# A change to a kernel

A Trainium2 kernel in raw Bass. Each change is traced through the code before it is run; then its result is given, and at the end why.

## The inputs

From the reference program:

~~~python
D_MODEL = 1024
BATCH = 1
SEQ = 256
DEPTH = 1
HEAD_DIM = 64
D_MIX = D_MODEL
N_HEADS_A = (D_MIX // 2) // HEAD_DIM
N_KV_A = 2
N_HEADS_B = (D_MIX // 2) // HEAD_DIM
DILATED_CONFIGS = ((128, 1), (512, 4), (2048, 16))
Q_BLOCK = 128
GRID_W = 64
ROPE_THETA = 10000.0
D_FF = 2816
EPS = 1e-6
NEG_INF = -1e30
A_Q = N_HEADS_A * HEAD_DIM
A_KV = N_KV_A * HEAD_DIM
B_QKV = N_HEADS_B * HEAD_DIM
QKV_COLS = A_Q + 2 * A_KV + 3 * B_QKV
QKV_SPLITS = (A_Q, A_Q + A_KV, A_Q + 2 * A_KV, A_Q + 2 * A_KV + B_QKV, A_Q + 2 * A_KV + 2 * B_QKV)
DEPTH_2 = 2
RG_WIDTH = 512
RG_HEADS = 8
RG_HEAD_DIM = RG_WIDTH // RG_HEADS
RG_CONV = 4
RG_C = 8.0
SB_HEADS = 8
SB_HEAD_DIM = 64
SB_WIDTH = SB_HEADS * SB_HEAD_DIM
SB_QBLOCK = 128
AB_IN = 2 * RG_WIDTH + 3 * SB_WIDTH
AB_MIX = RG_WIDTH + SB_WIDTH
S5_WIDTH = 512
S5_GROUP = 16
S5_GROUPS = S5_WIDTH // S5_GROUP
S5_STATE = 64
MOBA_HEADS = 4
MOBA_HEAD_DIM = 128
MOBA_WIDTH = MOBA_HEADS * MOBA_HEAD_DIM
MOBA_BLOCK = 256
MOBA_TOPK = 3
def setup_inputs(seed=0):
    out = dict(first_inputs(seed))
    for name, value in second_inputs(seed + 1).items():
        if name != "x":
            out[name + "_2"] = value
    return out
def setup_inputs(seed=0):
    import zlib
    import numpy as np
    out = dict(_drawn_inputs(seed))
    spreads = {}
    factors = {'ffn1_post_g': 3.761,
     'mix_post_g': 3.157,
     'q_norm_g': 5.809,
     'k_norm_g': 5.641,
     'ffn2_pre_g': 5.547,
     'ffn2_post_g': 7.597,
     'ab_norm_2': 8.0,
     'ab_conv_b_2': 4.82,
     'ab_gate_a_b_2': 29.134,
     'ab_gate_x_b_2': 24.065,
     'cd_norm_2': 124.736,
     'cd_lam_re_2': 64.0,
     'cd_lam_im_2': 37.76,
     'cd_log_dt_2': 45.064,
     'cd_b_re_2': 53.344,
     'cd_b_im_2': 51.032,
     'cd_c_re_2': 54.144,
     'cd_c_im_2': 52.552,
     'cd_glu_b_2': 200.0,
     'ffn_norm_2': 21.382,
     'final_norm_2': 192.588}
    for name, (base, spread) in spreads.items():
        noise = np.random.default_rng([zlib.crc32(name.encode()), seed]).standard_normal(out[name].shape)
        drawn = base * np.exp(spread * noise) if base else spread * noise
        out[name] = __import__('jax').numpy.asarray(drawn.astype(out[name].dtype))
    for name, factor in factors.items():
        out[name] = (out[name] * factor).astype(out[name].dtype)
    return out
~~~

## The kernel

This version passes the check below. Parts that the changes do not touch are left out, as marked.

~~~python
from contextlib import ExitStack
import math
import numpy as np
import concourse.bass as bass
from concourse import mybir
F32 = mybir.dt.float32
F32R = mybir.dt.float32r
ACT = mybir.ActivationFunctionType
ALU = mybir.AluOpType
AX = mybir.AxisListType
P = 128
SEQ = 256
TT = SEQ // P
D = 1024
KC = D // P
FF = 2816
FCH = FF // P
HD = 64
EPS = 1e-6
NEG = -1e30
GU = 2 * KC * P
N_NORM = 7
S5_TILES = 16
TWO_PI = 2 * math.pi
S5_T = 4
S5_C = SEQ // S5_T
C1 = 6.28125
C2 = 0.0019350051879882812
C3 = TWO_PI - C1 - C2
MAGIC = 1.5 * 2.0 ** 23
ROPE_THETA = 10000.0
GRID_W = 64
COL_GAIN = 0
COL_CONV = COL_GAIN + N_NORM * KC
COL_CONVB = COL_CONV + 16
COL_BA = COL_CONVB + 4
COL_BX = COL_BA + 4
COL_LAM = COL_BX + 4
COL_DSKIP = COL_LAM + 4
COL_GLUB = COL_DSKIP + 4
COL_LR = COL_GLUB + 4
COL_LI = COL_LR + S5_TILES
COL_LDT = COL_LI + S5_TILES
COL_SEL = COL_LDT + S5_TILES
COL_HALFPI = COL_SEL + 2
COL_EPS = COL_HALFPI + 1
N_COLS = COL_EPS + 2
MIX_IN = (9, 10, 8)
MIX_OUT = 4
PAIRS = 8
ORDER0 = (2, 0, 1, 3, 5, 7, 4, 6, 8)
# ... lines 52 to 58 stand in the diff
    return sum(min(max((i if g == f else FCH) - first, 0), end - first) for g in range(f + 1) for first, end in BOTH[g])
ROPES = (2, 0, 1, 3, 5, 4, 6)
ROPE_AT = (0, 1, 2, 3, 4, 6, 7)
def out_half(m, j):
    return (j + (m == 2)) % 2
STICK_Z = (4, 6, 2, 4)
STICK_R = (6, 2, 4, 2)
STICK_OUT = (6, 7, 4, 5)
STREAM = [("ffn", 0), ("mix", 0), ("ffn", 1), ("mix", 1), ("ffn", 2), ("mix", 2), ("ffn", 3)]
def part_base(kind, n):
    at = 0
    for k, m in STREAM:
        if (k, m) == (kind, n):
            return at
        at += FCH if k == "ffn" else MIX_IN[m] + MIX_OUT
    return at
FFN_ITEM = [part_base("ffn", n) for n in range(4)]
MIX_ITEM = [part_base("mix", n) for n in range(3)]
N_ITEMS = FFN_ITEM[3] + FCH
def stored_at(item):
    for m, order in enumerate((ORDER0, ORDER1, ORDER2)):
        if 0 <= item - MIX_ITEM[m] < len(order):
            return MIX_ITEM[m] + order[item - MIX_ITEM[m]]
    return item
UNITS = [sum(MIX_IN[:m]) + MIX_OUT * m for m in range(4)]
class Step:
    def __init__(self, sem):
        self.sem, self.count = sem, 0
    def mark(self, instruction):
        self.count += 1
        instruction.then_inc(self.sem, 1)
    def done(self, engine):
        engine.wait_ge(self.sem, self.count)
def build(nc, a):
    with ExitStack() as ctx:
        def sb(name, shape, dtype=F32):
            return ctx.enter_context(nc.sbuf_tensor(name, shape, dtype))
        def sem(name):
            return ctx.enter_context(nc.semaphore(name))
        x = sb("x", [P, TT, D])
        hT_both = sb("hT", [P, KC, 2, SEQ], F32R)
        hT = [hT_both[:, :, part, :] for part in range(2)]
        gu_raw = sb("gu_raw", [P, 2, GU])
        dn_raw = sb("dn_raw", [P, 2, D])
        gu = [sb("gu_" + part, [P, 2, GU], F32R) for part in ("high", "low")]
        dn = [sb("dn_" + part, [P, 2, D], F32R) for part in ("high", "low")]
        act_s = [sb("act_" + part, [P, 2, SEQ], F32R) for part in ("high", "low")]
        ffn_s = sb("ffn_s", [P, 4, SEQ])
        sil_s, prod_s = ffn_s[:, 0:2, :], ffn_s[:, 2:4, :]
        gpost = sb("gpost", [P, 2, D])
        ident = sb("ident", [P, P])
        cols = sb("cols", [P, N_COLS])
        s5in = sb("s5in", [P, 6 * SEQ])
        s5c = s5in[:, 0:5 * SEQ].rearrange("p (k n) -> p k n", k=5)
        trow = s5in[:, 5 * SEQ:]
        bb_tail = sb("bb", [P, 2, 4 * P])
        small = sb("small", [P, 352])
        stat = sb("stat", [P, 20, 4])
        TABLES = 11008
        chw = sb("chw", [P, 8, SEQ])[:, :, :]
        scratch = sb("scratch", [P, TABLES + 2 * S5_TILES * SEQ])
        ps = ctx.enter_context(nc.psum_tensor("ps", [P, 8 * 512], F32))
        def bank(i, n=1):
            return ps[:, i * 512:(i + n) * 512]
        at, limit = [0], [TABLES + 2 * S5_TILES * SEQ]
        def take(n):
            at[0] += n
            assert at[0] <= limit[0], at[0]
            return scratch[:, at[0] - n:at[0]]
# ... lines 128 to 171 left out
        after = at[0]
# ... lines 173 to 192 left out
        after = at[0]
# ... lines 194 to 210 left out
        s = {n: sem(n) for n in [
# ... lines 212 to 215 left out
            "gate_scaled", "gate_sum", "up_sum", "gate_rest", "up_rest", "gelu_done", "vfree",
            "gu_high", "gu_split", "dn_high", "dn_split",
            "gate_ready", "up_ready", "silu_ready", "prod_done", "act_high", "act_ready", "down_done",
# ... lines 219 to 234 left out
        def during(i, r):
            if r is None:
                return (lambda c: c + i), (lambda c: loaded(c + i))
            return (lambda c: r * 2 + (c + i)), (lambda c: r * 16 + loaded(c + i))
        PASSES = ((0, 0), (0, 1), (1, 0))
        def wait_used(engine, g):
            for f in range(4):
                if FFN_ITEM[f] <= g < FFN_ITEM[f] + FCH:
                    engine.wait_ge(s["up_ready"], FCH * f + g - FFN_ITEM[f] + 1)
# ... lines 244 to 246 left out
        def wait_bank(engine, p, k):
            n = p // 2
            if p % 2 == 0:
                engine.wait_ge(*((s["ffn_bank"], 3 * n + k + 1) if k < 3 else (s["down_done"], FCH * (n + 1))))
# ... lines 251 to 292 left out
        def chunk_done(n, c):
            return KC * n + (c if n in (1, 3) else c // 2 * 2 + 1) + 1
        block = ctx.enter_context(nc.Block())
        @block.sync
        def _(sp_):
# ... lines 298 to 309 left out
                        u, c = first_out + (g - first_out) // 2 * 2, out_half(m, g - first_out) * 1024
                        sp_.dma_start(gu_raw[:, slot, :].rearrange("p (u n) -> p u n", u=2),
                                      a["wgu"][u:u + 2, :, c:c + 1024].rearrange("u p n -> p u n")) \
                           .then_inc(gu_loaded[slot], 16)
                        return
                sp_.dma_start(gu_raw[:, slot, :], a["wgu"][stored_at(g) if isinstance(g, int) else g]).then_inc(gu_loaded[slot], 16)
            def load_dn(d, slot, guard=True):
                if guard:
                    sp_.wait_ge(s["dn_split"], d - 1)
                sp_.dma_start(dn_raw[:, slot, :], a["wdn"][d]).then_inc(dn_loaded[slot], 16)
            for g in range(1, 4):
                if g == 2:
                    for d in range(2):
                        load_dn(d, d, guard=False)
                load_gu(g, g % 2, guard=g >= 2)
            for kind, n in STREAM:
                if kind == "ffn":
                    base, d0 = FFN_ITEM[n], FCH * n
                    load_dn(d0 + 2, d0 % 2)
                    whole = (FCH - 4 if n == 0 else min(FCH - 2, N_ITEMS - 4 - base)) // 2
                    with sp_.Fori(0, whole) as r:
                        for h in range(2):
                            load_gu(r * 2 + (base + h + 4), (base + h) % 2)
                            load_dn(r * 2 + (d0 + h + 3), (d0 + h + 3) % 2)
                    for i in range(2 * whole, FCH):
                        if base + i + 4 < N_ITEMS:
                            load_gu(base + i + 4, (base + i) % 2)
                        if i <= FCH - 2 and d0 + i + 3 < 4 * FCH:
                            load_dn(d0 + i + 3, (d0 + i + 3) % 2)
                else:
                    for g in range(MIX_ITEM[n] + 4, MIX_ITEM[n] + MIX_IN[n] + MIX_OUT + 4):
                        load_gu(g, g % 2)
            for name, value, t, half in (("final_dve", 1, 0, 1), ("final_pool", 1, 0, 0), ("final_dve", 2, 1, 0)):
                hs = slice(half * 512, half * 512 + 512)
                sp_.wait_ge(s[name], value)
                sp_.dma_start(a["out"][:, t, hs], postw[:, t, hs]).then_inc(s["out_stored"], 16)
            sp_.wait_ge(s["out_stored"], 16 * 2 * TT)
        @block.tensor
        def _(pe):
            def transposes(n, t, h):
                for c in range(4 * h, 4 * h + 4):
                    if c % 4 == 0 and n == 0:
                        pe.wait_ge(s["x_loaded%d" % h], 16)
                    elif c % 4 == 0:
                        wait_x(pe, n - 1, 2 * t + h)
                    i = nc.tensor.transpose(chunk(n, c)[:, t * P:(t + 1) * P], x[:, t, c * P:(c + 1) * P],
                                            ident[:, :])
                    if t == 1:
                        i.then_inc(s["hT_psum"], 1)
            def fill(n, b):
                for _ in range(n):
                    nc.tensor.matmul(bank(b)[:, SEQ:SEQ + P], ident[:, :], ident[:, :], start=True, stop=True)
            def broadcast_rinv(k, b):
                pe.wait_ge(s["rinv_ready"], TT * (0, 2, 3, 4, 5, 6)[k] + TT)
                for t in range(TT):
                    i = nc.tensor.matmul(bank(b)[:, t * P:(t + 1) * P],
                                         st["rinv"][:, t:t + 1].broadcast_to([P, P]), ident[:, :],
                                         start=True, stop=True)
                i.then_inc(s["rB_psum"], 1)
            def wait_hT(n, k):
                pe.wait_ge(s["hT_low"], KC * n + k + 1)
            def gate_up(h, sl, item, G, both=False, first=None, between=None):
                if first == 0:
                    pe.wait_ge(s["first_low"], 4)
                else:
                    pe.wait_ge(s["gu_split"], item + 1)
                if not isinstance(G, int) or G >= 2:
                    pe.wait_ge(s["prod_done"], G - 1)
                for w in range(2):
# ... lines 379 to 384 stand in the diff
                            nc.tensor.matmul(out, gu[0][:, sl, o:o + P],
                                             hT_both[:, k, :, :].rearrange("p a s -> p (a s)"),
                                             start=k == 0, stop=False)
                        for k in range(KC):
                            o = (w * KC + k) * P
                            i = nc.tensor.matmul(out[:, 0:SEQ], gu[1][:, sl, o:o + P], hT[0][:, k, :],
                                                 start=False, stop=k == KC - 1)
                    for k in range(0 if both else KC):
                        if between is not None and (w, k) == (1, 0):
                            between()
                        o = (w * KC + k) * P
                        for pw_, px in PASSES:
                            i = nc.tensor.matmul(out[:, 0:SEQ], gu[pw_][:, sl, o:o + P], hT[px][:, k, :],
                                                 start=(pw_, px, k) == (0, 0, 0),
                                                 stop=(pw_, px, k) == (1, 0, KC - 1))
                    i.then_inc(s["gate_ready" if w == 0 else "up_ready"], 1)
            def gate_up_first(sl, item, G, n, after_two):
                if n > 0:
                    pe.wait_ge(s["gu_split"], item + 1)
                    pe.wait_ge(s["prod_done"], G)
                for k in range(KC):
                    if k == (2 if n else 1):
                        after_two()
                    if n == 0 and k % 2 == 0:
                        pe.wait_ge(*((s["first_low"], k // 2 + 1) if k < 6 else (s["gu_split"], 1)))
# ... lines 410 to 419 stand in the diff
                pe.wait_ge(s["dn_split"], G + 1)
                pe.wait_ge(s["act_ready"], G + 1)
                for t in range(TT):
                    for half in range(2):
                        for px, pw_ in PASSES:
                            i = nc.tensor.matmul(bank(2 * t + half), act_s[px][:, h, t * P:(t + 1) * P],
                                                 dn[pw_][:, h, half * 512:half * 512 + 512],
                                                 start=False, stop=(px, pw_) == (1, 0))
                        i.then_inc(s["ffn_bank" if (t, half) != (1, 1) else "down_done"], 1)
            def down(h, G, start=False):
                pe.wait_ge(s["dn_split"], G + 1)
                pe.wait_ge(s["act_ready"], G + 1)
                for t in range(TT):
                    for px, pw_ in PASSES:
                        for half in range(2):
                            i = nc.tensor.matmul(bank(2 * t + half), act_s[px][:, h, t * P:(t + 1) * P],
                                                 dn[pw_][:, h, half * 512:half * 512 + 512],
                                                 start=start and (px, pw_) == (0, 0), stop=False)
                i.then_inc(s["down_done"], 1)
# ... lines 439 to 448 stand in the diff
                            gate_up(h, (base + h) % 2, r * 2 + (base + h), r * 2 + (G0 + h), both_at(f, first))
                            down(1 - h, r * 2 + (G0 + h - 1))
                down_last(1, G0 + FCH - 1)
            def project(m, v, feature, halves=range(2)):
                item = MIX_ITEM[m] + v
                sl = item % 2
                pe.wait_ge(s["gu_split"], item + 1)
                if v >= 2:
                    wait_unit(pe, m, 0 if v < 4 else v - 2)
                for h in halves:
                    for k in range(KC):
                        for pw_, px in PASSES:
                            wk = gu[pw_][:, sl, k * SEQ:(k + 1) * SEQ]
                            cut_ = slice(h * P, (h + 1) * P)
                            lhsT, rhs = ((wk[:, cut_], hT[px][:, k, :]) if feature
                                         else (hT[px][:, k, cut_], wk))
                            i = nc.tensor.matmul(unit_bank(v)[:, h * SEQ:(h + 1) * SEQ], lhsT, rhs,
                                                 start=(pw_, px, k) == (0, 0, 0),
                                                 stop=(pw_, px, k) == (1, 0, KC - 1))
                if h == 1:
                    i.then_inc(s["proj_done"], 1)
            def project_first(m, n, feature, after_three):
                item = MIX_ITEM[m]
                sl = item % 2
                pe.wait_ge(s["gu_split"], item + 1)
                for k in range(KC):
                    wait_hT(n, k)
                    if k == 3:
                        after_three()
                    for h in range(2):
                        for pw_, px in PASSES:
                            wk = gu[pw_][:, sl, k * SEQ:(k + 1) * SEQ]
                            cut_ = slice(h * P, (h + 1) * P)
                            lhsT, rhs = ((wk[:, cut_], hT[px][:, k, :]) if feature
                                         else (hT[px][:, k, cut_], wk))
                            i = nc.tensor.matmul(unit_bank(0)[:, h * SEQ:(h + 1) * SEQ], lhsT, rhs,
                                                 start=(pw_, px, k) == (0, 0, 0),
                                                 stop=(pw_, px, k) == (1, 0, KC - 1))
                i.then_inc(s["proj_done"], 1)
            def rest_of_x(n):
                transposes(n, 0, 1)
                transposes(n, 1, 1)
            def rope_transposes(k):
                pe.wait_ge(s["rop_ready"], k + 1)
                if k:
                    pe.wait_ge(s["ropT_evac"], k)
                w = rope_heads(ROPES[k]) * HD
                for c in range(w // P):
                    for t in range(TT):
                        i = nc.tensor.transpose(bank(2)[:, c * SEQ + t * P:c * SEQ + (t + 1) * P],
                                                rop[:, k % 2, t * w + c * P:t * w + (c + 1) * P], ident[:, :])
                i.then_inc(s["ropT_psum"], 1)
            def pair_scores(p):
                pe.wait_ge(s["ropT_evac"], (2, 2, 3, 3, 5, 5, 7, 7)[p])
                if p:
                    pe.wait_ge(s["p_ready" if p <= PAIRS // 2 else "max_ready"], p)
                c = p % 4
                for t in range(TT):
                    for e in range(2):
                        half = slice(64 * e, 64 * e + 64)
                        q, k = (qT[0], kTA[half, :]) if p < PAIRS // 2 else (qT[1], kTB[half, c, :])
                        i = nc.tensor.matmul(bank(4 + e)[:, t * SEQ:(t + 1) * SEQ],
                                             q[half, c, t * P:(t + 1) * P], k, start=True, stop=True)
                i.then_inc(s["s_ready"], 1)
            def pair_transposes(p):
                pe.wait_ge(s["pn_ready"], p + 1)
                if p:
                    pe.wait_ge(s["pt_ready"], p)
                for e in range(2):
# ... lines 518 to 539 left out
            def out_unit(m, j, t, ks, ready):
# ... lines 541 to 544 left out
                for k in ks:
                    pe.wait_ge(*ready(k))
                    for pw_, px in PASSES:
                        both = gu[pw_][:, item % 2, :].rearrange("p (u k n) -> p k u n", u=2, k=4)[:, k - own]
                        i = nc.tensor.matmul(out, oT[px][:, k, t * P:(t + 1) * P], both,
                                             start=(pw_, px, k) == (0, 0, own) and j % 2 == 0,
                                             stop=(pw_, px, k) == (1, 0, own + 3) and j % 2 == 1)
# ... lines 552 to 583 left out
            for _ in range(10):
                nc.tensor.matmul(bank(0)[:, 0:P], prod_s[:, 0, 0:P], prod_s[:, 0, 0:P], start=True, stop=True)
# ... lines 586 to 751 left out
            for c in range(4):
                for first in (True, False):
                    for part in range(2):
                        for q in range(4):
                            j = 4 * c + q
                            rhs = (c_raw[:, part, j, :] if first
                                   else cc(part, j // 8)[:, j % 8, 0:S5_T - 1, :].rearrange("p k m -> p (k m)"))
                            a0 = c * P + (0 if first else 32)
                            i = nc.tensor.matmul(bank(6)[32 * q:32 * q + 32, a0:a0 + (32 if first else 96)],
# ... lines 761 to 830 left out
            own, heads = range(4), range(4, KC)
# ... lines 832 to 839 left out
        def _(act):
# ... lines 841 to 857 left out
                step.done(act)
                nc.scalar.activation(lam["e"], lam["e"], ACT.Exp, scale=-1.0).then_inc(s["lam_e"], 1)
            def gu_high(g):
                if g >= 2:
                    wait_used(act, g - 2)
                act.wait_ge(gu_loaded[g % 2], loaded(g))
                nc.scalar.activation(gu[0][:, g % 2, :], gu_raw[:, g % 2, :], ACT.Copy) \
                  .then_inc(s["gu_high"], 1)
            def gu_high_half(g, w):
                wait_used(act, g - 2)
                act.wait_ge(gu_loaded[g % 2], loaded(g))
                ws = slice(w * 1024, w * 1024 + 1024)
                nc.scalar.activation(gu[0][:, g % 2, ws], gu_raw[:, g % 2, ws], ACT.Copy) \
                  .then_inc(s["half_high" if w == 0 else "gu_high"], 1)
            def dn_high_first(f):
                act.wait_ge(dn_loaded[0], loaded(FCH * f))
                nc.scalar.activation(dn[0][:, 0, :], dn_raw[:, 0, :], ACT.Copy).then_inc(s["dn_high"], 1)
            def warm_sqrt():
                step.mark(nc.scalar.activation(st["warm"][:, 0:1], col(COL_HALFPI), ACT.Sqrt))
                step.done(act)
            def norm(n, tiles=range(TT)):
                for t in tiles:
                    if n == 0:
                        act.wait_ge(s["x_loaded%d" % t], 16)
                    else:
                        for half in range(2):
                            wait_x(act, n - 1, 2 * t + half)
                    nc.scalar.activation(postw[:, t, :], x[:, t, :], ACT.Square,
                                         accum_out=st["ss"][:, t:t + 1]).then_inc(s["sq_done"], 1)
                    act.wait_ge(s["sq_done"], TT * n + t + 1)
                    nc.scalar.activation(st["std"][:, t:t + 1], st["ss"][:, t:t + 1], ACT.Sqrt,
                                         scale=1.0 / D, bias=col(COL_EPS)).then_inc(s["std_ready"], 1)
            def norm_last():
                for k in range(3):
                    t, half = k // 2, k % 2
                    wait_x(act, 6, k)
                    nc.scalar.activation(squares[:, k, :], x[:, t, half * 512:half * 512 + 512], ACT.Square,
                                         accum_out=st["ss"][:, k:k + 1]).then_inc(s["sq_done"], 1)
                    act.wait_ge(s["sq_done"], TT * N_NORM + k + 1)
                    if half == 0:
                        step.mark(nc.scalar.activation(st["mean0"][:, t:t + 1], st["ss"][:, k:k + 1],
                                                       ACT.Identity, scale=1.0 / D, bias=col(COL_EPS)))
                        step.done(act)
                    if k:
                        if k == 2:
                            act.wait_ge(s["final_square"], 1)
                        nc.scalar.activation(st["std"][:, t:t + 1], st["ss"][:, 2 * t + 1:2 * t + 2], ACT.Sqrt,
                                             scale=1.0 / D, bias=st["mean0"][:, t:t + 1]) \
                          .then_inc(s["std_ready"], 1)
                act.wait_ge(s["rinv_ready"], TT * N_NORM + TT)
                act.wait_ge(s["final_gain"], 2)
                nc.scalar.activation(postw[:, 1, 512:], postw[:, 1, 512:], ACT.Copy,
                                     scale=st["rinv"][:, 1:2]).then_inc(s["final_act"], 1)
                act.wait_ge(s["final_act"], 1)
                act.dma_start(a["out"][:, 1, 512:], postw[:, 1, 512:]).then_inc(s["out_stored"], 16)
            def norm_out(n, chunks=range(KC)):
                for c in chunks:
                    act.wait_ge(s["hT_psum"], chunk_done(n, c))
                    nc.scalar.activation(hT[0][:, c, :], chunk(n, c), ACT.Copy, scale=col(COL_GAIN + n * KC + c)) \
                      .then_inc(s["hT_high"], 1)
            def ffn(f, side={}):
                base, G0 = FFN_ITEM[f], FCH * f
                def step_of(i, r=None, at=0):
                    both = both_at(f, at)
                    plain, arrived = during(i, r)
                    h, static = i % 2, r is None
                    sl = (base + i) % 2
                    late = static and i == 0 and f > 0
                    def silu():
# ... lines 927 to 942 stand in the diff
                        nc.scalar.activation(gu[0][:, sl, 0:GU // 2], gu_raw[:, sl, 0:GU // 2], ACT.Copy) \
                          .then_inc(s["last_half"], 1)
                        act.wait_ge(s["up_ready"], plain(G0 + 1))
                        nc.scalar.activation(gu[0][:, sl, GU // 2:], gu_raw[:, sl, GU // 2:], ACT.Copy) \
                          .then_inc(s["gu_high"], 1)
                    elif not static or base + i + 2 < N_ITEMS:
                        act.wait_ge(gu_loaded[sl], arrived(base + 2))
                        act.wait_ge(s["up_ready"], plain(G0 + 1))
                        nc.scalar.activation(gu[0][:, sl, :], gu_raw[:, sl, :], ACT.Copy) \
                          .then_inc(s["gu_high"], 1)
                    if late:
                        silu()
                    if not static or i < FCH - 1:
                        act.wait_ge(dn_loaded[1 - h], arrived(G0 + 1))
                        if not static or G0 + i > 0:
                            act.wait_ge(s["down_done"], plain(G0))
                        nc.scalar.activation(dn[0][:, 1 - h, :], dn_raw[:, 1 - h, :], ACT.Copy) \
                          .then_inc(s["dn_high"], 1)
                step_of(0)
                step_of(1)
                first = 2
                for i in range(2, FCH, 2):
                    if both_at(f, i) != both_at(f, i - 2) and i > first:
                        with act.Fori(first // 2, i // 2) as r:
                            for h in range(2):
                                step_of(h, r, first)
                        first = i
                    if i < FCH - 2 and not (side.keys() & {i, i + 1}):
                        continue
                    if i > first:
                        with act.Fori(first // 2, i // 2) as r:
                            for h in range(2):
                                step_of(h, r, first)
                    for k in (i, i + 1):
                        step_of(k, None, i)
                        if k in side:
                            side[k]()
                    first = i + 2
            def evacuate(m, v, dst):
                act.wait_ge(s["proj_done"], UNITS[m] + v + 1)
                for t in range(TT):
                    i = nc.scalar.activation(dst[:, t, :], bank(v % 2)[:, t * SEQ:(t + 1) * SEQ], ACT.Copy,
                                             scale=st["rinv"][:, t:t + 1])
                i.then_inc(s["proj_free"], 1)
            def out_high(m, u):
                gu_high(MIX_ITEM[m] + MIX_IN[m] + u + 2)
            def post_ffn(p):
                for t in range(TT):
                    wait_bank(act, p, 2 * t + 1)
                    act.wait_ge(s["gained"], 4 * p + t + 1)
                    nc.scalar.activation(squares[:, 2 * t:2 * t + 2, :].rearrange("p k n -> p (k n)"), bank(2 * t, 2),
                                         ACT.Square, scale=st["rinv"][:, t:t + 1],
                                         accum_out=st["pss"][:, t:t + 1]).then_inc(s["psq_done"], 1)
                    act.wait_ge(s["psq_done"], 3 * p + t + 1)
                    nc.scalar.activation(st["pstd"][:, t:t + 1], st["pss"][:, t:t + 1], ACT.Sqrt,
                                         scale=4.0 / D, bias=col(COL_EPS + 1)).then_inc(s["pstd_ready"], 1)
            def post_mix_square(k):
                t, first = k // 2, k % 2 == 0
                wait_bank(act, 1, k)
                nc.scalar.activation(squares[:, k, :], bank(k), ACT.Square,
                                     accum_out=st["pss"][:, k:k + 1]).then_inc(s["psq_done"], 1)
                act.wait_ge(s["psq_done"], 2 + (0, 2, 1, 3)[k] + 1)
                if first:
                    step.mark(nc.scalar.activation(st["pmean0"][:, t:t + 1], st["pss"][:, k:k + 1], ACT.Identity,
                                                   scale=1.0 / D, bias=col(COL_EPS)))
                    step.done(act)
                else:
                    nc.scalar.activation(st["pstd"][:, t:t + 1], st["pss"][:, k:k + 1], ACT.Sqrt, scale=1.0 / D,
                                         bias=st["pmean0"][:, t:t + 1]).then_inc(s["pstd_ready"], 1)
# ... lines 1012 to 1018 left out
            def head_pT_out(m):
# ... lines 1020 to 1022 left out
                nc.scalar.activation(pT[m], bank(4 + m % 2), ACT.Copy).then_inc(s["pt_ready"], 1)
            def head_high(m):
                act.wait_ge(s["v_done"], PAIRS + m + 1)
                nc.scalar.activation(oT[0][:, 4 + m, :], head_bank(m), ACT.Copy).then_inc(s["o_high"], 1)
# ... lines 1027 to 1029 left out
            for k in range(4):
# ... lines 1031 to 1033 left out
                nc.scalar.activation(by_gate(gu[0])[:, :, ks], by_gate(gu_raw)[:, :, ks], ACT.Copy) \
# ... lines 1035 to 1037 left out
            for w, done in enumerate(("first_high", "gu_high")):
                nc.scalar.activation(gu[0][:, 1, w * 1024:w * 1024 + 1024], gu_raw[:, 1, w * 1024:w * 1024 + 1024],
                                     ACT.Copy).then_inc(s[done], 1)
# ... lines 1041 to 1049 left out
            norm_out(1, range(4, KC))
            norm(1, (1,))
            def rope_in_out(k):
                act.wait_ge(s["ropT_psum"], k + 1)
                n = rope_heads(ROPES[k]) // 2
                nc.scalar.activation(rope_dst(ROPES[k]), bank(2)[:, 0:n * SEQ]
                                     .rearrange("p (c q) -> p c q", q=SEQ), ACT.Copy) \
                  .then_inc(s["ropT_evac"], 1)
            def rope_raw(k):
# ... lines 1059 to 1066 left out
                for t in range(TT):
                    if r == 2:
                        nc.scalar.activation(vA[:, t, :], src[:, t, P:2 * P], ACT.Copy,
                                             scale=st["rinv"][:, t:t + 1])
                    i = nc.scalar.activation(raw[:, k % 2, t * w:(t + 1) * w], src[:, t, 0:w], ACT.Copy,
# ... lines 1072 to 1077 left out
            def values_in(v):
                act.wait_ge(s["proj_done"], v + 1)
                c = 0 if v == 5 else SEQ
                for t in range(TT):
                    i = nc.scalar.activation(vB[:, t, c:c + SEQ], bank(v % 2)[:, t * SEQ:(t + 1) * SEQ], ACT.Copy,
# ... lines 1083 to 1097 left out
            def pair_pT_out(p):
# ... lines 1099 to 1101 left out
                nc.scalar.activation(pair_pT[:, p % 2, :], bank(6, 2), ACT.Copy).then_inc(s["pt_ready"], 1)
            def pair_high(p):
                act.wait_ge(s["v_done"], p + 1)
                nc.scalar.activation(oT[0][:, p, :], pair_bank(p)[:, 0:SEQ], ACT.Copy).then_inc(s["o_high"], 1)
# ... lines 1106 to 1168 left out
            norm_out(2, range(4, KC))
# ... lines 1170 to 1197 left out
            ffn(1, {2: s5_coefficients, 4: stick_constants, FCH - 4: lambda: trig_tables(0), FCH - 3: lambda: trig_tables(1)})
# ... lines 1199 to 1202 left out
            norm_out(3, range(4, KC))
# ... lines 1204 to 1216 left out
            def stick_high(b):
                act.wait_ge(s["sbo_psum"], b + 1)
                nc.scalar.activation(oT[0][:, 4 + b, :], bank(STICK_OUT[b])[:, 0:SEQ], ACT.Copy) \
# ... lines 1220 to 1270 left out
            for c in range(4):
                act.wait_ge(s["rg_y"], c + 1)
                nc.scalar.activation(oT[0][:, c, :], xc[:, c, :], ACT.Copy).then_inc(s["rg_high"], 1)
# ... lines 1274 to 1285 left out
            norm_out(4, range(4, KC))
# ... lines 1287 to 1299 left out
            nc.scalar.activation(chw[:, 4:8, :], bank(4, 2), ACT.Copy).then_inc(s["bT_ready"], 1)
            next_high2(1)
            act.wait_ge(s["lag_psum"], 1)
            nc.scalar.activation(lag.rearrange("p c l m -> p (c l m)"), bank(6), ACT.Copy).then_inc(s["lag_ready"], 1)
# ... lines 1304 to 1337 left out
            for c in range(4):
                act.wait_ge(s["s5_y"], c + 1)
                nc.scalar.activation(oT[0][:, c, :].rearrange("p (s b) -> p s b", b=S5_T), in_time(yT[:, c, :]),
                                     ACT.Copy).then_inc(s["s5_high"], 1)
# ... lines 1342 to 1347 left out
            norm_out(6, range(4, KC))
# ... lines 1349 to 1354 left out
        def _(dve):
            step = Step(s["dve_step"])
            def gu_low(g):
                dve.wait_ge(s["gu_high"], g + 1)
                nc.vector.tensor_tensor(gu[1][:, g % 2, :], gu_raw[:, g % 2, :], gu[0][:, g % 2, :],
                                        ALU.subtract).then_inc(s["gu_split"], 1)
            def gu_low_half(g, w):
                ws = slice(w * 1024, w * 1024 + 1024)
                i = nc.vector.tensor_tensor(gu[1][:, g % 2, ws], gu_raw[:, g % 2, ws], gu[0][:, g % 2, ws],
# ... lines 1364 to 1369 left out
            def next_splits(f):
                dve.wait_ge(s["dn_high"], FCH * f + 1)
                nc.vector.tensor_tensor(dn[1][:, 0, :], dn_raw[:, 0, :], dn[0][:, 0, :], ALU.subtract) \
                  .then_inc(s["dn_split"], 1)
            def low_of(c, src, name, value, done, dst=hT):
# ... lines 1375 to 1385 left out
            def norm_low(n, chunks=range(KC)):
                for c in chunks:
                    dve.wait_ge(s["hT_high"], chunk_done(n, c))
                    nc.vector.scalar_tensor_tensor(
                        hT[1][:, c, :], chunk(n, c),
                        col(COL_GAIN + n * KC + c), hT[0][:, c, :], ALU.mult, ALU.subtract) \
# ... lines 1392 to 1407 left out
            def ffn(f, side={}):
                base, G0 = FFN_ITEM[f], FCH * f
                def step_of(i, r=None, at=0):
                    both = both_at(f, at)
                    plain, arrived = during(i, r)
                    h, static = i % 2, r is None
                    own = static and i == 0
                    gate, up = (bank(0), bank(2)) if own else (bank(4 + h), bank(6 + h))
                    dve.wait_ge(s["gate_ready"], plain(G0 + 1))
                    if static and i == 0:
                        row_scale((0, 1, 3, 5)[f], 1)
                    nth = plain(both_count(f, at) - at + 1)
                    if not both:
                        nc.vector.tensor_tensor(sil_s[:, h, :], gate[:, 0:SEQ], rB[:, :], ALU.mult) \
                          .then_inc(s["gate_scaled"], 1)
                    else:
                        dve.wait_ge(s["gate_rest"], nth)
                        nc.vector.tensor_tensor(sil_s[:, h, :], gate[:, 0:SEQ], sil_s[:, h, :], ALU.add) \
                          .then_inc(s["gate_sum"], 1)
                        dve.wait_ge(s["gate_sum"], nth)
                        nc.vector.tensor_tensor(sil_s[:, h, :], sil_s[:, h, :], rB[:, :], ALU.mult) \
                          .then_inc(s["gate_scaled"], 1)
                    halves = static and i == FCH - 1 and f < 2
                    sl = (base + i) % 2
                    if halves:
                        dve.wait_ge(s["last_half"], f + 1)
                        nc.vector.tensor_tensor(gu[1][:, sl, 0:GU // 2], gu_raw[:, sl, 0:GU // 2],
                                                gu[0][:, sl, 0:GU // 2], ALU.subtract)
                    dve.wait_ge(s["up_ready"], plain(G0 + 1))
                    if not static or G0 + i >= 2:
                        dve.wait_ge(s["act_ready"], plain(G0 - 1))
                    up_sum = up[:, 0:SEQ]
                    if both:
                        up_sum = prod_s[:, h, :]
                        dve.wait_ge(s["up_rest"], nth)
                        nc.vector.tensor_tensor(up_sum, up[:, 0:SEQ], up_sum, ALU.add).then_inc(s["up_sum"], 1)
                        dve.wait_ge(s["up_sum"], nth)
                    dve.wait_ge(s["silu_ready"], plain(G0 + 1))
                    nc.vector.tensor_tensor(prod_s[:, h, :], sil_s[:, h, :], up_sum,
                                            ALU.mult).then_inc(s["prod_done"], 1)
                    dve.wait_ge(s["prod_done"], plain(G0 + 1))
                    if not static or G0 + i >= 2:
                        dve.wait_ge(s["down_done"], plain(G0 - 1))
                    nc.vector.tensor_copy(act_s[0][:, h, :], prod_s[:, h, :]).then_inc(s["act_high"], 1)
                    dve.wait_ge(s["act_high"], plain(G0 + 1))
                    nc.vector.tensor_tensor(act_s[1][:, h, :], prod_s[:, h, :], act_s[0][:, h, :],
                                            ALU.subtract).then_inc(s["act_ready"], 1)
                    if halves:
                        dve.wait_ge(s["gu_high"], plain(base + 3))
                        nc.vector.tensor_tensor(gu[1][:, sl, GU // 2:], gu_raw[:, sl, GU // 2:],
                                                gu[0][:, sl, GU // 2:], ALU.subtract).then_inc(s["gu_split"], 1)
                    elif not static or (base + i + 2 < N_ITEMS and (f, i) != (2, FCH - 1)):
                        dve.wait_ge(s["gu_high"], plain(base + 3))
                        nc.vector.tensor_tensor(gu[1][:, sl, :], gu_raw[:, sl, :], gu[0][:, sl, :],
                                                ALU.subtract).then_inc(s["gu_split"], 1)
                    if not static or i < FCH - 1:
                        dve.wait_ge(s["dn_high"], plain(G0 + 2))
# ... lines 1465 to 1469 left out
                first = 2
                for i in range(2, FCH, 2):
                    if both_at(f, i) != both_at(f, i - 2) and i > first:
                        with dve.Fori(first // 2, i // 2) as r:
                            for h in range(2):
                                step_of(h, r, first)
                        first = i
                    if i < FCH - 2 and not (side.keys() & {i, i + 1}):
                        continue
                    if i > first:
                        with dve.Fori(first // 2, i // 2) as r:
                            for h in range(2):
                                step_of(h, r, first)
# ... lines 1483 to 1486 left out
                    first = i + 2
# ... lines 1488 to 1515 left out
            def after_ffn(p):
# ... lines 1517 to 1530 left out
                norm_low(p + 1, range(3, KC))
# ... lines 1532 to 1551 left out
            nc.vector.memset(prod_s[:, 0, 0:P], 0.0).then_inc(s["filler_set"], 1)
            dve.wait_ge(s["early_loaded"], 16)
            for k in range(4):
                dve.wait_ge(*((s["first_high"], k + 1) if k < 3 else (s["gu_high"], 1)))
                ks = slice(k * 256, k * 256 + 256)
                nc.vector.tensor_tensor(by_gate(gu[1])[:, :, ks], by_gate(gu_raw)[:, :, ks], by_gate(gu[0])[:, :, ks],
# ... lines 1558 to 1732 left out
            norm_low(2, range(4, KC))
# ... lines 1734 to 1842 left out
            norm_low(4, range(4, KC))
# ... lines 1844 to 1942 left out
            norm_low(6, range(4, KC))
# ... lines 1944 to 2117 left out
def kernel(**inputs):
# ... lines 2119 to 2124 left out
    def ffn_gu(gate, up):
        return np.stack([by_rows(m).reshape(P, KC, FCH, P) for m in (gate, up)], axis=1) \
                 .transpose(3, 0, 1, 2, 4).reshape(FCH, P, GU)
    def mix_gu(blocks):
        wide = np.concatenate(blocks, axis=1)
        return by_rows(wide).reshape(P, KC, -1, SEQ).transpose(2, 0, 1, 3).reshape(-1, P, GU)
# ... lines 2131 to 2145 left out
    wdn = wdn.reshape(4 * FCH, P, D)
    def column(v):
        return v.reshape(-1, P).T
    G, N, PG = 32, 64, 16
# ... lines 2150 to 2226 left out
~~~

## The check

Each version is built for the chip and then run in the instruction-level simulator with its race detector on. The run must end, and the outputs must be finite and agree with the reference within bounds. A version can fail by a data race, a semaphore race, a deadlock, NaN or inf, wrong values, a read of memory that it has not written, or a refusal by the build. The simulator fills memory that was never written with NaN and refuses most reads of bytes that still belong to an earlier tile.

## Change 1, to the kernel above

~~~diff
--- before.py
+++ after.py
@@ -52,7 +52,7 @@
 ORDER1 = (0, 1, 4, 6, 5, 7, 2, 3, 8, 9)
 ORDER2 = (0, 1, 2, 4, 6, 3, 5, 7)
 HEADS = 4
-BOTH = (((2, 20),),) * 4
+BOTH = (((0, 20),),) * 4
 def both_at(f, i):
     return any(first <= i < end for first, end in BOTH[f])
 def both_count(f, i):
@@ -379,6 +379,8 @@
                     if first == 0 and w == 1:
                         pe.wait_ge(s["gu_split"], item + 1)
                     out = bank(4 + 2 * w + h)
+                    if both and between is not None and w == 1:
+                        between()
                     if both:
                         for k in range(KC):
                             o = (w * KC + k) * P
@@ -410,10 +412,11 @@
                     wait_hT(n, k)
                     for w in range(2):
                         o = (w * KC + k) * P
-                        for pw_, px in PASSES:
-                            i = nc.tensor.matmul(bank(2 * w)[:, 0:SEQ], gu[pw_][:, sl, o:o + P], hT[px][:, k, :],
-                                                 start=(pw_, px, k) == (0, 0, 0),
-                                                 stop=(pw_, px, k) == (1, 0, KC - 1))
+                        nc.tensor.matmul(bank(2 * w), gu[0][:, sl, o:o + P],
+                                         hT_both[:, k, :, :].rearrange("p a s -> p (a s)"),
+                                         start=k == 0, stop=False)
+                        i = nc.tensor.matmul(bank(2 * w)[:, 0:SEQ], gu[1][:, sl, o:o + P], hT[0][:, k, :],
+                                             start=False, stop=k == KC - 1)
                         if k == KC - 1:
                             i.then_inc(s["gate_ready" if w == 0 else "up_ready"], 1)
             def down_last(h, G):
@@ -439,10 +442,10 @@
             def ffn(f, n, after_two=None):
                 base, G0 = FFN_ITEM[f], FCH * f
                 gate_up_first(base % 2, base, G0, n, after_two)
-                gate_up(1, 1 - base % 2, base + 1, G0 + 1, first=n,
+                gate_up(1, 1 - base % 2, base + 1, G0 + 1, both_at(f, 1), first=n,
                         between=lambda: broadcast_rinv((0, None, 1, None, 3, None, 5)[n], 1))
                 down(0, G0, start=True)
-                edges = sorted({2, FCH, *(e for pair in BOTH[f] for e in pair)})
+                edges = sorted({2, FCH, *(e for pair in BOTH[f] for e in pair if e > 2)})
                 for first, end in zip(edges, edges[1:]):
                     with pe.Fori(first // 2, end // 2) as r:
                         for h in range(2):
@@ -927,16 +930,20 @@
                         act.wait_ge(s["gate_scaled"], plain(G0 + 1))
                         nc.scalar.activation(sil_s[:, h, :], sil_s[:, h, :], ACT.Silu) \
                           .then_inc(s["silu_ready"], 1)
+                    gate, up = (bank(0), bank(2)) if static and i == 0 else (bank(4 + h), bank(6 + h))
+                    reused = not static or G0 + i >= 2
                     if both:
                         act.wait_ge(s["gate_ready"], plain(G0 + 1))
-                        act.wait_ge(s["prod_done"], plain(G0 - 1))
-                        nc.scalar.activation(sil_s[:, h, :], bank(4 + h)[:, SEQ:], ACT.Copy).then_inc(s["gate_rest"], 1)
+                        if reused:
+                            act.wait_ge(s["prod_done"], plain(G0 - 1))
+                        nc.scalar.activation(sil_s[:, h, :], gate[:, SEQ:], ACT.Copy).then_inc(s["gate_rest"], 1)
                     if not late:
                         silu()
                     if both:
                         act.wait_ge(s["up_ready"], plain(G0 + 1))
-                        act.wait_ge(s["act_ready"], plain(G0 - 1))
-                        nc.scalar.activation(prod_s[:, h, :], bank(6 + h)[:, SEQ:], ACT.Copy).then_inc(s["up_rest"], 1)
+                        if reused:
+                            act.wait_ge(s["act_ready"], plain(G0 - 1))
+                        nc.scalar.activation(prod_s[:, h, :], up[:, SEQ:], ACT.Copy).then_inc(s["up_rest"], 1)
                     if static and i == FCH - 1 and f < 2:
                         act.wait_ge(gu_loaded[sl], arrived(base + 2))
                         act.wait_ge(s["gate_ready"], plain(G0 + 1))
~~~

### Trace

1. The hunks, in order.
 - `BOTH` goes from (2, 20) to (0, 20) for all four FFNs. This moves `both_at`, `both_count` and every `nth`.
 - `gate_up` calls `between()` at w == 1 in the `both` form. That is the broadcast into bank 1, with semaphore `rB_psum`.
 - `gate_up_first` replaces three 256-column passes by one 512-column matmul into the whole of bank 0 or 2, plus one 256-column pass.
 - PE `ffn` passes `both_at(f, 1)` for item 1 (banks 5, 7) and filters `edges` by `e > 2`.
 - ACT `step_of` selects `gate, up` (banks 0, 2 for item 0) and guards two waits with `reused`. It touches `sil_s`, `prod_s`, `gate_rest`, `up_rest`.

2. Do the counts still match? `both_count(f, i)` is now min(i, 20) + 20f.
 - Items 0 and 1 have `at=0`, so `nth` = 20f + 0 - 0 + 1 + i, which is 20f+1 and 20f+2.
 - In the loop with first=2, `plain(both_count - at + 1)` is 2r + h + 20f + 2 - 2 + 1. At r=1 that gives 20f+3 and 20f+4; at r=9, h=1 it gives 20f+20.
 - ACT increments `gate_rest` and `up_rest` once for each of items 0 to 19, in order, so each wait matches its own increment.
 - Items 20, 21 have `both` false. FFN 1 opens at 21, after 20 increments.

3. Do PE, ACT and DVE split their loops alike? PE edges are {2, 20, 22}: Fori(1, 10) with `both_at(f, 2)` true, then Fori(10, 11) with false. On ACT and DVE the split test first differs at i=20. With `side` keys 2, 4, 18, 19 in FFN 1, `first` is already 20 there, and `step_of(k, None, 20)` reads `both` false. Keeping edge 0 would have added a Fori from 0; `if e > 2` drops it. DVE's calls for items 0 and 1 are among the omitted lines; the printed default `at=0` gives both true for them.

4. Is the new first matmul legal, and does it accumulate correctly?
 - `hT_both[:, k, :, :]` is [P, 2, 256], contiguous, so the moving operand is [P, 512] and the output one 2 KiB bank. The Trainium skill's tensor-engine page allows 128×512 moving.
 - At k=0 `start` clears and writes all 512 columns of bank 0 (w=0) or bank 2 (w=1). The following `gu[1]` pass adds to columns 0:256 without `start`.
 - For k = 1 to 7 both matmuls add. Left half: high·high + low·high. Right half: gu-high·hT-low. Their sum equals the three removed `PASSES`.
 - Alternating w only alternates banks, so neither start clears the other's bits.
 - Only the left-half matmul carries the last `stop`. The skill's PSUM page gives `last_mm` no effect on the bits, so the right half is complete as well.

5. Are the operands ready? `wait_hT(n, k)` waits for `hT_low`, whose DVE instruction first waited for `hT_high`, so both parts of chunk k exist. For n=0, `first_low` k//2+1 covers each pair of k slices, and `gu_split` 1 covers k 6 and 7. Item 1 keeps `first_low` 4, then `gu_split` item+1 before w=1.

6. Who else holds the right halves of banks 0 and 2? For n > 0 they held half 0 of tiles 0 and 1 of the previous post step. The transposes behind hT wait by `wait_x(pe, n - 1, 2 * t + h)` for the x values made from those banks, and chunk 0 needs t=0 and t=1. `fill` can write columns 256:384 of a bank with `start=True`. A fill of bank 0 or 2 during the accumulation would already have cleared the old left-half bits; after `gate_up_first`, the printed `ffn` calls none. The contents of `after_two` and the banks of `chunk` are not printed.

7. Does the moved broadcast keep its place? The old call ran at (w, k) == (1, 0), after the w=1 `gu_split` wait for n=0. The new one runs at the same point, and the loop `range(0 if both else KC)` is empty, so it is called once. DVE's `row_scale` still gets `rB_psum`.

8. Does ACT's read of bank 0 or 2 collide with another engine?
 - ACT waits `gate_ready` G0+1, which comes from the last w=0 matmul; PE then works in bank 2, 5, 7 or 1.
 - DVE may read bank 1 in `row_scale` but waits `gate_rest` before reading `gate[:, 0:SEQ]`.
 - Bank 2 follows with `up_ready`, then `up_rest`.
 - `down(0, G0, start=True)` overwrites banks 0 to 3 after `act_ready` G0+1, which DVE reaches only after `up_rest` and `gate_rest`.

9. Are banks 5 and 7 free for item 1's wider writes, and reused safely? Item 1 follows `wait_hT(n, 7)`, so any hT chunks there have been read. Item 3 waits `prod_done` G0+2, after item 1's `up_rest`. Item 2 in banks 4 and 6 waits `prod_done` G0+1.

10. Does dropping the waits expose `sil_s` or `prod_s`? `reused` is false only for f=0, items 0 and 1, the first use of each slot. The exception is `prod_s[:, 0, 0:P]`: DVE zeroes it and PE's ten warm-up matmuls read it. ACT writes it after `up_ready` 1, set by a later matmul, and the Trainium skill's tensor-engine page says matmuls finish in program order. For f=1, i=0 the waits are `prod_done` 21 and `act_ready` 21, which cover item 20, the last user of slot 0; i=1 gives 22 and covers item 21.

11. Can the new waits form a cycle?
 - f=0: ACT does gate_rest, silu, up_rest. DVE needs gate_rest and rB for gate_scaled; rB comes from PE in item 1, which needs no later ACT work. DVE then takes `up_rest` before `silu_ready`, and ACT issues both without waiting for `prod_done` of that item.
 - f>0: `late` puts silu after up_rest and `gu_high`. `up_ready` G0+1 comes from `gate_up_first`, before PE waits for act. DVE's `up_rest` wait is met before silu, and gate_scaled is already issued.
 The chain runs forward in both cases.

12. Is any mix use of `ffn_s` overtaken, since ACT now writes `prod_s` before silu? The omitted lines would show such a use; none is printed past the hT low parts that `up_ready` implies.

13. No fault survives. The riskiest new access is ACT's read of `up[:, SEQ:]` in bank 2 with its write into `prod_s` for item 0. It is closed by `act.wait_ge(s["up_ready"], plain(G0 + 1))` on one side and by DVE's `dve.wait_ge(s["up_rest"], nth)` on the other. The forecast is a pass; the residual risk lies in unprinted users of the right halves of banks 0 and 2.

Verdict before the run: it passes the check (chance of passing: 88 in 100).

### Result

The version passed the check. It also gave the right result on a Trainium2 chip.

## Why change 1 passed

A near version failed with a data race:

~~~text
RaceCondition: Single-core race (core 0)
READ(gu_high) without proper synchronization with prior op WRITE(gu_high) which is Activation instruction #26, but this READ is only synchronized with Activation instructions through #25.
Prior Instruction I-5029 : ACT Activation wait:S[up_ready]>=1 out=[dt.float32r@gu_high_set:[[4096, 128], [1, 2048]]] in=[dt.float32@gu_raw_set:[[4096, 128], [1, 2048]], 0, 1, 0] func=ActivationFunctionType.Copy  update:S[gu_high]++1
[cut]
~~~

From that version to this one:

~~~diff
--- before.py
+++ after.py
@@ -446,5 +446,5 @@
                         between=lambda: broadcast_rinv((0, None, 1, None, 3, None, 5)[n], 1))
                 down(0, G0, start=True)
-                edges = sorted({2, FCH, *(e for pair in BOTH[f] for e in pair)})
+                edges = sorted({2, FCH, *(e for pair in BOTH[f] for e in pair if e > 2)})
                 for first, end in zip(edges, edges[1:]):
                     with pe.Fori(first // 2, end // 2) as r:
~~~

The change moves items 0 and 1 of each FFN into the `both` range, and those items are already issued by `gate_up_first` and the static `gate_up(1, ...)`. The easiest break was PE's loop list. `edges` took every bound in `BOTH[f]`, so with (0, 20) it becomes {0, 2, 20, 22} and opens a `pe.Fori(0, 1)` that issues items 0 and 1 again. The filter `if e > 2` leaves {2, 20, 22}.

The near version lacks only that filter. Its repeated item 0 waits for `gu_split` 1, long met, and reads `gu[0]` slot 0. ACT meanwhile refills that slot for item 2, allowed by `up_ready` 1 from the first issue of item 0. The message's write fits: I-5029, `wait:S[up_ready]>=1`, 2048 columns of `gu_high_set`. The reader is not named; the repeated PE matmul is likely, since DVE's subtract waits for `gu_high` first.

In the passing version the next PE read of slot 0 is item 2, behind `gu_split` 3, which follows ACT's copy. The rule comes from the code: `up_ready` G0+1 frees the weight slot, so an item may be issued once only.

The trace in hindsight. The forecast was right. Step 3 decided it: "Keeping edge 0 would have added a Fori from 0; `if e > 2` drops it." It stopped short of the consequence, a second read of a slot already released by `up_ready`. 

Steps 2 and 3 rested on DVE's left-out calls for items 0 and 1, step 6 on the unprinted `after_two` and `chunk`, step 8 on the unprinted body of `row_scale`, and step 12 on left-out lines of the mix parts. The simulator pass settles those doubts for the checker. The reported right result on the chip speaks for that run.

To carry over. When a range constant that also builds loop bounds is widened to cover items already issued outside the loop, recompute each engine's trip list and check that no item is issued twice after its buffer slot has been released.
